# A change to a kernel

A Trainium2 kernel in raw Bass. Each change is traced through the code before it is run; then its result is given, and at the end why.

## The inputs

From the reference program:

~~~python
D_MODEL = 1024
BATCH = 1
SEQ = 512
DEPTH = 2
DEC_BATCH = 8
DEC_SEQ = 4
PAST_LEN = 2048
PAGE_SIZE = 128
SSM_GROUP = 16
N_GROUPS = D_MODEL // SSM_GROUP
SSM_STATE = 64
HEAD_DIM = 64
N_HEADS = D_MODEL // HEAD_DIM
N_KV_HEADS = 4
Q_PER_KV = N_HEADS // N_KV_HEADS
WINDOW = 128
NUM_BUCKETS = 32
MAX_DISTANCE = 128
D_FF = ((8 * D_MODEL // 3 + 127) // 128) * 128
CONV_WIDTH = 3
PLE_DIM = 256
N_A_LAYERS = DEPTH // 2
N_B_LAYERS = DEPTH - N_A_LAYERS
EPS = 1e-6
kernel_name = 'yoco_s5_swa_sink_convffn_step'
~~~

The reference program's inputs, by name, type and shape:

~~~text
x_prompt: float32 [1, 512, 1024]
x_sample: float32 [8, 4, 1024]
state_ssm_re: float32 [1, 8, 64, 64]
state_ssm_im: float32 [1, 8, 64, 64]
state_ffn_conv: float32 [2, 8, 2, 5632]
cache_k_win: float32 [8, 128, 4, 64]
cache_v_win: float32 [8, 128, 4, 64]
p_prompt: float32 [2, 1, 512, 256]
p_sample: float32 [2, 8, 4, 256]
g_mix: float32 [2, 1024]
g_ffn: float32 [2, 1024]
g_ple: float32 [2, 1024]
ssm_lam_re: float32 [1, 64, 64]
ssm_lam_im: float32 [1, 64, 64]
ssm_log_dt: float32 [1, 64]
ssm_b_re: float32 [1, 64, 64, 16]
ssm_b_im: float32 [1, 64, 64, 16]
ssm_c_re: float32 [1, 64, 16, 64]
ssm_c_im: float32 [1, 64, 16, 64]
ssm_d: float32 [1, 1024]
w_glu: float32 [1, 1024, 2048]
b_glu: float32 [1, 2048]
g_kv: float32 [1024]
w_k: float32 [1024, 256]
w_v: float32 [1024, 256]
k_norm: float32 [64]
w_q: float32 [1, 1024, 1024]
q_norm: float32 [1, 64]
sinks: float32 [1, 16]
w_o: float32 [1, 1024, 1024]
rel_bias: float32 [32, 16]
w_up: float32 [2, 1024, 5632]
conv_w: float32 [2, 3, 5632]
conv_b: float32 [2, 5632]
w_down: float32 [2, 2816, 1024]
w_ple_in: float32 [2, 256, 1024]
w_ple_gate: float32 [2, 1024, 1024]
~~~

## The kernel

This version passes the check below. Parts that the changes do not touch are left out, as marked.

~~~python
import math
from contextlib import ExitStack
import numpy as np
import concourse.bass as bass
from concourse import mybir
F32 = mybir.dt.float32
F32R = mybir.dt.float32r
I32 = mybir.dt.int32
ALU = mybir.AluOpType
ACT = mybir.ActivationFunctionType
AX_X = mybir.AxisListType.X
P = 128
D = 1024
KC = D // P
SEQ = 512
NSEQ = 8
STEPS = 4
NTOK = SEQ + NSEQ * STEPS
HT = NTOK // 2
HP = SEQ // 2
HS_ = HT - HP
NBLK = SEQ // STEPS
HB = HT // STEPS
HPB = HP // STEPS
NCOL = NTOK // STEPS
PAIRS = 32
FQ = 4
CG = 16
FF = 2816
FC = FF // P
EXT = 2 + SEQ + NSEQ * (2 + STEPS)
# ... lines 32 to 38 left out
NBUCK = 32
MAXD = 128
PLE = 256
SLOT = 11
EPS = 1e-6
NEG = -1.0e30
BW = 384
# ... lines 46 to 52 stand in the diff
    c[:, C_ID:C_ID + P] = np.eye(P, dtype=np.float32)
    for x in range(BW):
        d = BW - P - 1 - x
        if 0 <= d <= WIN:
            half = NBUCK // 2
            if d < half:
                b = d
# ... lines 60 to 69 left out
    for row in range(P):
        c[row, C_BM + 32 + row // STEPS % RQ] = 1.0
# ... lines 72 to 76 left out
        self.eng, self.sem, self.base, self.k, self.i, self.per = eng, sem, 0, 0, None, 0
    def link(self, ins):
        self.k += 1
        ins.then_inc(self.sem, 1)
        at = self.base + self.k
        self.eng.wait_ge(self.sem, at if self.i is None else self.i * self.per + at)
# ... lines 83 to 89 left out
def build(nc, x_prompt, x_sample, state_ssm_re, state_ssm_im, state_ffn_conv, cache_k_win, cache_v_win,
# ... lines 91 to 95 left out
    with ExitStack() as ctx:
# ... lines 97 to 114 left out
        def sem(name):
            name, _ = shared(name)
            if name not in sems:
                sems[name] = ctx.enter_context(nc.semaphore(name))
            return sems[name]
        def before(name):
            return shared(name)[1]
        base = (nc.sbuf_base + 31) // 32 * 32
        room = (nc.sbuf_usable_end - base) // 32 * 32
        ctx.enter_context(nc.sbuf_tensor("arena", [P, room // 4 - 8], F32))
# ... lines 125 to 133 left out
        H = perm("H", [P, KC, NTOK])
        n_at = perm.at
        NH = perm("NH", [P, KC, NTOK], F32R)
        nl_at = perm.at
        NL = perm("NL", [P, KC, NTOK], F32R)
        RAW = perm("RAW", [P, 2, SLOT, P])
        SPL = perm("SPL", [P, 2, 2, SLOT, P], F32R)
        WK = perm("WK", [P, 4, WKW])
        RSTD = perm("RSTD", [P, NTOK])
# ... lines 143 to 145 left out
        VEC = perm("VEC", [P, V_N])
# ... lines 147 to 150 left out
        TT = RSTD
        SQ = WK[:, 0, 0:NTOK]
        NT = [WK[:, 1, 0:NTOK], WK[:, 2, 0:NTOK]]
        SG = WK[:, 3, 0:NTOK]
        U = nc.alloc_sbuf_tensor_at("U", [P, KC, NTOK], F32, offset=n_at)
        PC = nc.alloc_sbuf_tensor_at("PC", [P, KC, NTOK], F32, offset=nl_at)
        ph1 = Region(perm.at)
        EROT = ph1("EROT", [P, 2, PAIRS, NBLK])
        CAC = ph1("CAC", [P, 5, 2, PAIRS, CG])
        H0 = ph1("H0", [P, 2, NSEQ, PAIRS])
        VSM = ph1("VSM", [P, 2, NSEQ, PAIRS])
        FS = ph1("FS", [P, 2, PAIRS])
# ... lines 163 to 175 stand in the diff
        T1 = WK[:, 2:4, :].rearrange("p a b -> p (a b)")[:, 0:2 * FQ * NBLK]
        YT, ZT = WK[:, 0, 0:NTOK], WK[:, 1, 0:NTOK]
        XS = nc.alloc_sbuf_tensor_at("XS", [P, 5, D], F32, offset=xs_at)
        stg = Region(max(xs_room, xs_at + 5 * D * 4))
        LAMS = stg("LAMS", [64, P])
        VECS = stg("VECS", [V_N, P])
        CPS = stg("CPS", [88, 4, P])
        CS_ = stg("CSTG", [P, 2, 4, P])
# ... lines 184 to 190 stand in the diff
        AH = ff("AH", [P, FC, NTOK], F32R)
        AL = ff("AL", [P, FC, NTOK], F32R)
        PTH = ff("PTH", [P, 2, NTOK], F32R)
        PTL = ff("PTL", [P, 2, NTOK], F32R)
        CSP = ff("CSP", [P, 2 * FC, 2 * NSEQ])
        CT = ff("CT", [P, 2 * FC, 18])
        fst = Region(perm.at)
# ... lines 198 to 202 left out
        FSO = nc.alloc_sbuf_tensor_at("FSO", [PAIRS, 2, P], F32, offset=xs_at)
# ... lines 204 to 206 left out
        QN = at("QN", [P, KC, NTOK])
        KN = at("KN", [P, 2, NTOK])
        VT = at("VT", [P, 2, NTOK])
# ... lines 210 to 232 left out
        ACC = ctx.enter_context(nc.psum_tensor("ACC", [P, 4, 512], F32))
        SS = ctx.enter_context(nc.psum_tensor("SS", [P, 2, 512], F32))
        MI = ctx.enter_context(nc.psum_tensor("MI", [P, 2, 512], F32))
# ... lines 236 to 250 left out
        def _(sp):
            LOAD = [sem("load0"), sem("load1")]
            with nc.allow_non_contiguous_dma(reason="64 small elements"):
                sp.dma_start(IDN[:], consts[:, C_ID:C_ID + P]).then_inc(sem("const_in"), 16)
                sp.dma_start(SEL[:], consts[0:2, C_SEL:C_SEL + P]).then_inc(sem("const_in"), 16)
                sp.dma_start(LAMS[0:32, :], ssm_lam_re[0].rearrange("(q a) s -> q (a s)", a=2)).then_inc(sem("lam_in"), 16)
                sp.dma_start(LAMS[32:64, :], ssm_lam_im[0].rearrange("(q a) s -> q (a s)", a=2)).then_inc(sem("lam_in"), 16)
                sp.dma_start(LD2[:], ssm_log_dt[0].rearrange("(q a) -> a q", a=2)).then_inc(sem("lam_in"), 16)
            for r, src in enumerate((ssm_b_re, ssm_b_im)):
                sp.dma_start(BC[:, r], src[0].rearrange("(q a) s c -> (a s) q c", a=2)).then_inc(sem("b_in"), 16)
            for r, src in enumerate((ssm_c_re, ssm_c_im)):
                for t in range(4):
                    for a in range(2):
                        sp.dma_start(CS_[:, r, t, 64 * a:64 * a + 64],
                                     src[0].rearrange("(t q a) c s -> t a q c s", t=4, a=2)[t, a]).then_inc(sem("c_in"), 16)
            for b in range(4):
                sp.dma_start(XS[:, b, :], x_prompt[0, P * b:P * b + P, :]).then_inc(sem("x_in"), 16)
            sp.dma_start(XS[0:32, 4, :], x_sample.rearrange("b t d -> (b t) d")).then_inc(sem("x_in"), 16)
            for at0, src in ((V_GMIX, g_mix), (V_GFFN, g_ffn), (V_GPLE, g_ple)):
                sp.dma_start(VECS[at0:at0 + 16, :], src.rearrange("l (c p) -> (l c) p", p=P)).then_inc(sem("vec_in"), 16)
            sp.dma_start(VECS[V_GKV:V_GKV + 8, :], g_kv.rearrange("(c p) -> c p", p=P)).then_inc(sem("vec_in"), 16)
            sp.dma_start(VECS[V_D:V_D + 8, :], ssm_d.rearrange("l (c p) -> (l c) p", p=P)).then_inc(sem("vec_in"), 16)
            sp.dma_start(VECS[V_BGLU:V_BGLU + 16, :], b_glu.rearrange("l (c p) -> (l c) p", p=P)).then_inc(sem("vec_in"), 16)
            for row, src in ((V_KN, k_norm.rearrange("(a d) -> a d", a=1)), (V_QN, q_norm)):
                for a in range(2):
                    sp.dma_start(VECS[row:row + 1, 64 * a:64 * a + 64], src).then_inc(sem("vec_in"), 16)
            for r, src in enumerate((state_ssm_re, state_ssm_im)):
                for hf in range(2):
                    sp.dma_start(STS[:, r, hf, :],
                                 src[0].rearrange("b (h q a) s -> h b q (a s)", h=2, a=2)[hf]).then_inc(sem("st_in"), 16)
            for l in range(2):
                sp.dma_start(CPS[0:44, 2 * l, :], conv_b[l].rearrange("(c p) -> c p", p=P)).then_inc(sem("cp_in"), 16)
                sp.dma_start(CPS[44:88, 2 * l, :], conv_w[l, 0].rearrange("(c p) -> c p", p=P)).then_inc(sem("cp_in"), 16)
                sp.dma_start(CPS[0:44, 2 * l + 1, :], conv_w[l, 1].rearrange("(c p) -> c p", p=P)).then_inc(sem("cp_in"), 16)
                sp.dma_start(CPS[44:88, 2 * l + 1, :], conv_w[l, 2].rearrange("(c p) -> c p", p=P)).then_inc(sem("cp_in"), 16)
            def columns(w, c0, n=P):
                return w.rearrange("(k p) n -> p k n", p=P)[:, :, bass.ds(c0, n)]
            def stream(name, parts):
                def turn(i, free):
                    for u in range(2):
                        if free:
                            sp.wait_ge(sem("split_done"), i * 2 + (strip_of(name, u) - 1))
                        todo = parts(i, u)
                        for dst, src in todo:
                            sp.dma_start(dst, src).then_inc(LOAD[u], 64 // len(todo))
# ... lines 296 to 301 stand in the diff
                    with sp.Fori(0, n) as i:
                        turn(i, True)
            def up_parts(l):
                return lambda i, u: [(RAW[:, u, 0:KC, :], columns(w_up[l], i * P + FF * u))]
            def down_parts(l):
                return lambda i, u: [(RAW[:, u, 0:SLOT, :],
                                      w_down[l, SLOT * P * u:SLOT * P * (u + 1), :].rearrange("(k p) n -> p k n", p=P)[:, :, bass.ds(i * P, P)])]
# ... lines 309 to 315 left out
            for s in range(4):
                sp.wait_ge(sem("split_done"), strip_of("kv", s) - 1)
                sp.dma_start(RAW[:, s % 2, 0:KC, :], columns((w_k, w_v)[s // 2], (s % 2) * P)).then_inc(LOAD[s % 2], 64)
            for s in range(8):
                p2, r = s // 4, s % 4
                sp.wait_ge(sem("split_done"), strip_of("q", s) - 1)
                for a in range(2):
                    sp.dma_start(RAW[:, s % 2, 0:KC, HD * a:HD * a + HD],
# ... lines 324 to 332 left out
        def _(pool):
            chain = Chain(pool, sem("pool_chain"))
            LOAD = [sem("load0"), sem("load1")]
            PIN = nc.gpsimd
            chain.link(PIN.memset(ONES[:], 1.0))
            chain.link(PIN.memset(EPSB[:], EPS))
            chain.link(PIN.memset(BONES[0:64, 64:128], 0.0))
            chain.link(PIN.memset(BONES[64:128, 0:64], 0.0))
            chain.link(PIN.memset(BONES[0:64, 0:64], 1.0))
            chain.link(PIN.memset(BONES[64:128, 64:128], 1.0))
            PIN.memset(TIC[:], 0.0).then_inc(sem("ones_set"), 1)
            pool.wait_ge(sem("a_ready"), 1)
            pool.wait_ge(sem("c_turned"), 2)
            def wide(j):
                return PR[:, j, :].unsqueeze(2).to_broadcast([P, PAIRS, CG])
            tab = [TAB[:, j, :].rearrange("p (q c) -> p q c", c=CG) for j in range(2)]
            for i in range(4):
                for o in range(2):
                    chain.link(PIN.tensor_tensor(tab[0], CAC[:, i, 0], wide(A_RE + o), ALU.mult))
                    chain.link(PIN.tensor_tensor(tab[1], CAC[:, i, 1], wide(A_IM - o), ALU.mult))
                    chain.link(PIN.tensor_tensor(CAC[:, i + 1, o], tab[0], tab[1], (ALU.subtract, ALU.add)[o]))
            PIN.memset(TAB[:, 0, 0:1], 0.0).then_inc(sem("ca_ready"), 1)
            pool.wait_ge(sem("x_turned"), KC + 1)
# ... lines 356 to 361 stand in the diff
                pool.wait_ge(LOAD[u], (n - u) * 32 + 64)
                if count:
                    pool.wait_ge(sem("strip_done"), n - 1)
                PIN.tensor_tensor(TIC[:], EPSB[:], EPSB[:], ALU.add)
                PIN.tensor_scalar(hi, RAW[:, u, 0:kt, :], 1.0, 1.0, ALU.mult, ALU.mult).then_inc(sem("high_done"), 1)
                pool.wait_ge(sem("high_done"), n + 1)
                PIN.tensor_tensor(lo, RAW[:, u, 0:kt, :], hi.bitcast(F32), ALU.subtract).then_inc(sem("split_done"), 1)
# ... lines 369 to 377 left out
        def _(pe):
            mm = nc.tensor.matmul
            tr = nc.tensor.transpose
            def turn(out, in_, rows):
                return tr(out, in_, IDN[0:rows, 0:rows])
            pe.wait_ge(sem("const_in"), 32)
            pe.wait_ge(sem("lam_in"), 48)
            turn(SS[:, 0, 0:64], LAMS[:], 64)
            mm(SS[:, 0, 64:96], SEL[:], LD2[:], start=True, stop=True).then_inc(sem("lam_turned"), 1)
# ... lines 387 to 392 left out
            for m in range(KC):
                if m >= 2:
                    pe.wait_ge(sem("x_turned"), m - 1)
                for b in range(4):
                    last = turn(MI[:, m % 2, P * b:P * b + P], XS[:, b, P * m:P * m + P], P)
                last.then_inc(sem("x_made"), 1)
            for m in range(KC):
                last = turn(ACC[:, 0, 32 * m:32 * m + 32], XS[0:32, 4, P * m:P * m + P], 32)
            last.then_inc(sem("x_made"), 1)
            pe.wait_ge(sem("vec_in"), 160)
            turn(SS[:, 1, 0:V_N], VECS[:], V_N).then_inc(sem("vec_made"), 1)
            pe.wait_ge(sem("cp_in"), 128)
            for t in range(4):
                last = turn(ACC[:, 1, 88 * t:88 * t + 88], CPS[:, t, :], 88)
# ... lines 407 to 409 left out
            for r in range(2):
                for h in range(2):
                    last = turn(MI[:, r, P * h:P * h + P], STS[:, r, h, :], P)
            last.then_inc(sem("st_made"), 1)
            def sumsq(name, m, start=False, stop=False):
                pe.wait_ge(sem(name + "_sq"), m + 1 + before(name + "_sq"))
                for h in range(2):
                    last = mm(SS[:, h, 0:HT], ONES[:], SQ[:, HT * h:HT * h + HT], start=start, stop=stop)
                last.then_inc(sem(name + "_summed"), 1)
            pe.wait_ge(sem("ones_set"), 1)
            pe.wait_ge(sem("lam_taken"), 1)
            pe.wait_ge(sem("vec_done"), 1)
# ... lines 422 to 468 stand in the diff
                            rows = slice(32 * q, 32 * q + 32)
# ... lines 470 to 495 stand in the diff
                for h in range(2):
                    last = turn(MI[:, 0, P * (2 * r + h):P * (2 * r + h) + P],
                                VSM[:, r, 4 * h:4 * h + 4, :].rearrange("p b q -> p (b q)"), P)
            last.then_inc(sem("fs_turned"), 1)
            def product(u, out, kt, k0, xh, xl, start, stop, w0=0, ready=None):
                for k in range(kt):
                    if ready:
                        pe.wait_ge(sem(ready), k0 + k + 1 + before(ready))
                    for n, (w, x) in enumerate(((0, xh), (0, xl), (1, xh))):
                        for h in range(2):
                            last = mm(out[:, h, :], SPL[:, u, w, w0 + k, :], x[:, k0 + k, HT * h:HT * h + HT],
# ... lines 507 to 516 left out
            pe.wait_ge(sem("v_taken"), KC)
            glu(0, ready="z_split", free=False)
            glu(1)
            pe.wait_ge(sem("y_taken"), KC)
# ... lines 521 to 613 left out
            mm(MI[0:16, 0, 0:BW], RB[:], OHB[:], start=True, stop=True).then_inc(sem("rb_made"), 1)
# ... lines 615 to 769 left out
            for b in range(5):
                if b >= 2:
                    pe.wait_ge(sem("y_done"), b - 1)
                for m in range(KC):
                    if b < 4:
                        src = H[:, m, HT * (b // 2) + P * (b % 2):HT * (b // 2) + P * (b % 2) + P]
# ... lines 776 to 780 left out
        def _(act):
            chain = Chain(act, sem("act_chain"))
            A = nc.scalar.activation
            def copy(out, in_, **kw):
                return A(out, in_, ACT.Copy, **kw)
            def store(dst, src):
                act.dma_start(dst, src).then_inc(sem("out"), 16)
                outs[0] += 16
            def square(name, m, src, first=False, count=None):
# ... lines 790 to 792 left out
                A(SQ, src, ACT.Square).then_inc(sem(name + "_sq"), 1)
            def root(name):
                act.wait_ge(sem(name + "_summed"), KC + before(name + "_summed"))
                A(halves(RSTD[:]), SS[:, :, 0:HT], ACT.Sqrt, bias=EPSB[:], scale=1.0 / D).then_inc(sem(name + "_root"), 1)
            def high(name, dst):
                with act.Fori(0, KC // 2) as i:
                    for u in range(2):
                        act.wait_ge(sem(name + "_nt"), i * 2 + (u + 1) + before(name + "_nt"))
                        copy(dst[:, i * 2 + u, :], NT[u]).then_inc(sem(name + "_high"), 1)
            for r in range(2):
                act.wait_ge(sem("c_made"), r + 1)
                copy(CAC[:, 0, r].rearrange("p q c -> p (q c)"), ACC[:, 2 + r, :]).then_inc(sem("c_turned"), 1)
            for m in range(KC):
                act.wait_ge(sem("x_made"), m + 1)
                copy(halves(H[:, m, :])[:, :, 0:HP], MI[:, m % 2, :].rearrange("p (h t) -> p h t", h=2)).then_inc(sem("x_turned"), 1)
            act.wait_ge(sem("x_made"), KC + 1)
            copy(H[:].rearrange("p m (h t) -> p m h t", h=2)[:, :, :, HP:HT],
                 ACC[:, 0, 0:256].rearrange("p (m h t) -> p m h t", m=KC, h=2)).then_inc(sem("x_turned"), 1)
            act.wait_ge(sem("x_turned"), KC + 1)
            act.wait_ge(sem("vec_made"), 1)
            copy(VEC[:], SS[:, 1, 0:V_N]).then_inc(sem("vec_done"), 1)
            act.wait_ge(sem("cp_made"), 1)
            copy(CP[:].rearrange("p l v c -> p (l v c)"), ACC[:, 1, 0:352]).then_inc(sem("vec_done"), 1)
            act.wait_ge(sem("st_made"), 1)
            for r in range(2):
                copy(H0[:, r].rearrange("p b (h q) -> p h b q", h=2),
                     MI[:, r, 0:256].rearrange("p (h b q) -> p h b q", h=2, b=NSEQ)).then_inc(sem("h0_done"), 1)
            for m in range(KC):
                if m:
                    act.wait_ge(sem("n0_summed"), m + before("n0_summed"))
                A(SQ, H[:, m, :], ACT.Square).then_inc(sem("n0_sq"), 1)
# ... lines 824 to 831 stand in the diff
                for r in range(2):
                    d = dst[:, :, r, :].rearrange("p i (q a c) -> p i a q c", q=FQ, a=2)
                    s_ = CAC[:, i0:i0 + n, r, FQ * f:FQ * f + FQ, :]
# ... lines 835 to 842 stand in the diff
            expand_b(0)
# ... lines 844 to 852 stand in the diff
                    act.wait_ge(sem("z_split"), f)
                A(ZT, YT, ACT.Gelu_apprx_tanh).then_inc(sem("gelu_done"), 1)
                act.wait_ge(sem("gelu_done"), f + 1)
                copy(NH[:, f, :], ZT).then_inc(sem("z_high"), 1)
            for f in range(KC):
# ... lines 858 to 891 stand in the diff
                    gelu(f - 1)
            gelu(KC - 1)
            act.wait_ge(sem("fs_turned"), 1)
            copy(FSO[:].rearrange("q r n -> q (r n)"), MI[0:PAIRS, 1, 0:256])
            copy(VSO[:].rearrange("p r h n -> p (r h n)"), MI[:, 0, :]).then_inc(sem("fs_out"), 1)
            act.wait_ge(sem("fs_out"), 1)
            for r, (dp, ds_) in enumerate(((ssm_re_p, ssm_re_s), (ssm_im_p, ssm_im_s))):
# ... lines 899 to 908 left out
            def gate(i):
                act.wait_ge(sem("strip_done"), i * 2 + 2)
                act.wait_ge(sem("glu_taken0"), i)
                A(halves(SG), acc(1), ACT.Sigmoid, bias=VEC[:, bass.ds(i + (V_BGLU + KC), 1)]).then_inc(sem("glu_taken1"), 1)
            act.wait_ge(sem("strip_done"), 2)
            act.wait_ge(sem("z_split"), KC)
            A(halves(SG), acc(1), ACT.Sigmoid, bias=VEC[:, V_BGLU + KC:V_BGLU + KC + 1]).then_inc(sem("glu_taken1"), 1)
            gate(1)
            square("n1", 0, H[:, 0, :], True)
# ... lines 918 to 921 left out
            def up(l):
# ... lines 923 to 930 left out
                copy(PTH[:].rearrange("p c (h t) -> p c h t", h=2)[:, :, :, HP:HT],
                     ACC[:, 3, 0:64].rearrange("p (c h t) -> p c h t", c=2, h=2)).then_inc(sem("p_high%d" % l), 1)
                root(norm)
                high(norm, NH)
                def body(i, start=False):
                    for u, what in enumerate(("_gate", "_val")):
# ... lines 937 to 941 left out
                        copy(E[:, 2 + SEQ:EXT].rearrange("p (h b s) -> p h b s", h=2, s=6)[:, :, :, 2:6],
                             acc(u)[:, :, HP:HT].rearrange("p h (b t) -> p h b t", t=STEPS)).then_inc(sem(name + what), 1)
# ... lines 944 to 992 left out
            with nc.allow_non_contiguous_dma(reason="a few small vectors"):
                act.dma_start(SNK[:], sinks.to_broadcast([P, 16])).then_inc(sem("snk_in"), 16)
# ... lines 995 to 999 left out
            act.dma_start(bias_rows, RBR[:].unsqueeze(1).to_broadcast([16, P, BW])).then_inc(sem("rows_out"), 16)
# ... lines 1001 to 1008 left out
            for b in range(NSEQ):
                for k in range(KVH):
                    act.dma_start(SBT[16 * b:16 * b + 16, k, :], window(RQ * k, RQ * k + RQ, STEPS, WIN + STEPS)).then_inc(sem("sbt_in"), 16)
            high("xq", XQH)
            def head_square(n):
                src = KN[:, n, :] if n < 2 else QN[:, n - 2, :]
                if n:
                    act.wait_ge(sem("head_summed"), n)
                A(SQ, src, ACT.Square).then_inc(sem("head_sq"), 1)
            def head_root(n):
# ... lines 1019 to 1021 left out
                A(halves(SG), SS[:, :, 0:HT], ACT.Sqrt, bias=EPSB[:], scale=1.0 / HD).then_inc(sem("head_root"), 1)
# ... lines 1023 to 1072 left out
            def take_out(g):
# ... lines 1074 to 1077 left out
                copy(NH[rows, 4 * (kv // 2):4 * (kv // 2) + 4, tok:tok + P],
                     SS[rows, g % 2, :].rearrange("p (r t) -> p r t", r=4)).then_inc(sem("att_high"), 1)
# ... lines 1080 to 1112 left out
            for b in range(5):
# ... lines 1114 to 1117 left out
                copy(YS[0:rows, b % 2, :].rearrange("p (a n) -> p a n", a=2),
                     ACC[0:rows, 2 * (b % 2):2 * (b % 2) + 2, :]).then_inc(sem("y_done"), 1)
                act.wait_ge(sem("y_done"), b + 1)
                dst = y_prompt[0, P * b:P * b + P, :] if b < 4 else y_sample.rearrange("b t d -> (b t) d")
                act.dma_start(dst, YS[0:rows, b % 2, :]).then_inc(sem("y_out%d" % (b % 2)), 16)
# ... lines 1123 to 1125 left out
        def _(dve):
            chain = Chain(dve, sem("dve_chain"))
# ... lines 1128 to 1130 left out
            cp = nc.vector.tensor_copy
            def STT(out, in0, scalar, in1, op0, op1):
                return nc.vector.scalar_tensor_tensor(out=out, in0=in0, scalar=scalar, in1=in1, op0=op0, op1=op1)
            M_, A_, S_ = ALU.mult, ALU.add, ALU.subtract
            def pr(j):
                return PR[:, j, :]
# ... lines 1137 to 1139 left out
            cp(pr(X0), SS[:, 0, 64:96]).then_inc(sem("lam_taken"), 1)
# ... lines 1141 to 1154 left out
            def times(o_re, o_im, a_re, a_im, b_re, b_im):
                link(T(pr(X4), a_re, b_re, M_))
                link(T(pr(X5), a_im, b_im, M_))
                link(T(pr(X6), a_re, b_im, M_))
                link(T(pr(X7), a_im, b_re, M_))
                link(T(o_re, pr(X4), pr(X5), S_))
                link(T(o_im, pr(X6), pr(X7), A_))
# ... lines 1162 to 1180 left out
            link(T(pr(X5), pr(X5), pr(X1), A_))
            link(STT(pr(X6), pr(X5), -1.0, pr(X5), M_, ALU.max))
            link(TS(pr(X7), pr(X6), -1.0, 1.0, M_, A_))
            link(TS(pr(X6), pr(X6), -1.0, 2.0, M_, A_))
            link(T(pr(X6), pr(X6), pr(X5), M_))
            link(T(pr(X5), pr(X4), pr(X7), M_))
            link(T(pr(X8), pr(X3), pr(X6), M_))
            link(T(pr(C1), pr(X5), pr(X8), S_))
            link(T(pr(X5), pr(X3), pr(X7), M_))
            link(T(pr(X8), pr(X4), pr(X6), M_))
            link(T(pr(S1), pr(X5), pr(X8), A_))
            link(T(pr(A_RE), pr(MAG), pr(C1), M_))
            T(pr(A_IM), pr(MAG), pr(S1), M_).then_inc(sem("a_ready"), 1)
            dve.wait_ge(sem("a_ready"), 1)
            link(T(pr(X0), pr(LR), pr(LR), M_))
            link(T(pr(X1), pr(LI), pr(LI), M_))
            link(T(pr(X0), pr(X0), pr(X1), A_))
            link(nc.vector.reciprocal(pr(X0), pr(X0)))
            link(TS(pr(X1), pr(A_RE), 1.0, None, S_))
            link(T(pr(X2), pr(X1), pr(LR), M_))
            link(T(pr(X3), pr(A_IM), pr(LI), M_))
            link(T(pr(X2), pr(X2), pr(X3), A_))
            link(T(pr(F_RE), pr(X2), pr(X0), M_))
            link(T(pr(X2), pr(A_IM), pr(LR), M_))
            link(T(pr(X3), pr(X1), pr(LI), M_))
            link(T(pr(X2), pr(X2), pr(X3), S_))
            link(T(pr(F_IM), pr(X2), pr(X0), M_))
            times(pr(A2_RE), pr(A2_IM), pr(A_RE), pr(A_IM), pr(A_RE), pr(A_IM))
# ... lines 1209 to 1220 stand in the diff
                return x.rearrange("p (f q c) -> p f q c", f=KC, q=FQ)
            bc = [BC[:, r].rearrange("p (f q) c -> p f q c", q=FQ) for r in range(2)]
            te = [four(TE[:, j, 0:512]) for j in range(2)]
            for k in range(4):
                src = bc if k == 0 else [pc(k - 1, 0), pc(k - 1, 1)]
                re, im = (F_RE, F_IM) if k == 0 else (A_RE, A_IM)
                for o in range(2):
                    link(T(te[0], src[0], wide((re, im)[o]), M_))
                    link(T(te[1], src[1], wide((im, re)[o]), M_))
                    last = T(pc(k, o), te[0], te[1], (S_, A_)[o])
                    if k == 3 and o == 1:
# ... lines 1232 to 1261 stand in the diff
                last = nc.vector.memset(HSV[:, par, :, :, 0:1], 0.0)
                link(last)
            nc.vector.memset(TIC2[:], 0.0).then_inc(sem("e_ready"), 1)
# ... lines 1265 to 1292 stand in the diff
                    for q in range(FQ):
                        last = nc.vector.tensor_tensor_scan(
                            t1[:, r, NBLK * q:NBLK * q + NBLK], PR[:, R4, FQ * f + q:FQ * f + q + 1].to_broadcast([P, NBLK]),
                            v[:, r, NBLK * q:NBLK * q + NBLK], 0.0, M_, A_)
                link(last)
                link(T(v, t1, e[0], M_))
                link(T(t2, t1, e[1], M_))
                if f >= 2:
                    dve.wait_ge(sem("y_made"), f - 1)
                for r in range(2):
                    a = V[:, r]
                    b = T2[:, 1 - r]
                    op = (S_, A_)[r]
                    T(HSV[:, par, r, :, 1:HPB], a[:, :, 0:HPB - 1], b[:, :, 0:HPB - 1], op)
                    T(HSV[:, par, r, :, HB:HB + HPB], a[:, :, HPB - 1:NBLK - 1], b[:, :, HPB - 1:NBLK - 1], op)
# ... lines 1308 to 1319 stand in the diff
            for f in range(KC):
                scan(f)
                if f:
                    skip(f - 1)
            a4 = [pr(j).unsqueeze(1).to_broadcast([P, NSEQ, PAIRS]) for j in (A4_RE, A4_IM)]
            tv = [V[:, j].rearrange("p q c -> p (q c)")[:, 0:NSEQ * PAIRS].rearrange("p (b q) -> p b q", b=NSEQ) for j in range(2)]
            for r in range(2):
                link(T(tv[0], H0[:, 0], a4[r], M_))
                link(T(tv[1], H0[:, 1], a4[1 - r], M_))
                link(T(tv[0], tv[0], tv[1], (S_, A_)[r]))
# ... lines 1330 to 1335 left out
            with dve.Fori(0, KC) as i:
                dve.wait_ge(sem("strip_done"), i * 2 + 2)
                dve.wait_ge(sem("glu_taken1"), i + 1)
                STT(halves(NT[0]), acc(0), VEC[:, bass.ds(i + V_BGLU, 1)], halves(SG), A_, M_).then_inc(sem("glu_taken0"), 1)
                dve.wait_ge(sem("glu_taken0"), i + 1)
                T(H[:, i, :], H[:, i, :], NT[0], A_).then_inc(sem("n1_h"), 1)
                dve.wait_ge(sem("n1_h"), i + 1 + before("n1_h"))
            def normalize(name, g0, lo, hi, done):
                def chunk(m, u, later=True):
                    if later:
                        dve.wait_ge(sem(done), m - 1 + before(done))
                    STT(NT[u], H[:, m, :], VEC[:, bass.ds(m + g0, 1)] if later else VEC[:, g0 + m:g0 + m + 1], RSTD[:],
                        M_, M_).then_inc(sem(name + "_nt"), 1)
                def rest(m, u):
                    dve.wait_ge(sem(name + "_high"), m + 1 + before(name + "_high"))
                    T(lo[:, m, :], NT[u], hi[:, m, :].bitcast(F32), S_).then_inc(sem(done), 1)
# ... lines 1352 to 1360 left out
            def up(l):
# ... lines 1362 to 1375 left out
                def body(i, start=False):
                    for u, what in enumerate(("_gate", "_val")):
# ... lines 1378 to 1388 left out
                        STT(C, E[:, 0:CONV], col(1), C, M_, A_).then_inc(sem(name + ("_cg", "_cv")[u]), 1)
# ... lines 1390 to 1395 left out
                    T(halves(TT[:])[:, :, HP:HT].rearrange("p h (b t) -> p h b t", t=STEPS), smp(2), smp(3), M_).then_inc(sem(name + "_prod"), 1)
                    dve.wait_ge(sem(name + "_high"), i + 1 + before(name + "_high"))
                    T(AL[:, i, :], TT[:], AH[:, i, :].bitcast(F32), S_).then_inc(sem(name + "_low"), 1)
# ... lines 1399 to 1403 left out
            def add_chunks(stage, norm, per):
                with dve.Fori(0, KC // 2) as i:
                    for u in range(2):
                        dve.wait_ge(sem("strip_done"), i * (2 * per) + (first[stage] + per * (u + 1)))
                        T(halves(H[:, i * 2 + u, :]), acc(u), halves(H[:, i * 2 + u, :]), A_).then_inc(sem(norm + "_h"), 1)
            def ple(l):
# ... lines 1410 to 1413 left out
                with dve.Fori(0, KC) as i:
# ... lines 1415 to 1417 left out
                    T(H[:, i, :], H[:, i, :], NT[0], A_).then_inc(sem(nxt + "_h"), 1)
# ... lines 1419 to 1429 left out
            for n in range(10):
# ... lines 1431 to 1433 left out
                if n < 2:
                    STT(row, row, VEC[:, g:g + 1], SG, M_, M_).then_inc(sem("head_done"), 1)
                else:
                    STT(row, row, VEC[:, g:g + 1], SG, M_, M_).then_inc(sem("head_done"), 1)
# ... lines 1438 to 1470 left out
            def rest(g):
# ... lines 1472 to 1475 left out
                T(NL[rows, 4 * (kv // 2):4 * (kv // 2) + 4, tok:tok + P], SS[rows, g % 2, :].rearrange("p (r t) -> p r t", r=4),
                  NH[rows, 4 * (kv // 2):4 * (kv // 2) + 4, tok:tok + P].bitcast(F32), S_).then_inc(sem("att_taken"), 1)
# ... lines 1478 to 1489 left out
            for kv in range(KVH):
                rows = slice(HD * (kv % 2), HD * (kv % 2) + HD)
                for h in range(2):
                    dst = (slice(4 * (kv // 2), 4 * (kv // 2) + 4), slice(HT * h + HP, HT * h + HT))
# ... lines 1494 to 1502 left out
            cp(HSMP[:].rearrange("p m (h t) -> p m h t", h=2),
               H[:].rearrange("p m (h t) -> p m h t", h=2)[:, :, :, HP:HT]).then_inc(sem("hsmp"), 1)
# ... lines 1505 to 1526 left out
~~~

## The check

Each version is built for the chip and then run in the instruction-level simulator with its race detector on. The run must end, and the outputs must be finite and agree with the reference within bounds. A version can fail by a data race, a semaphore race, a deadlock, NaN or inf, wrong values, a read of memory that it has not written, or a refusal by the build. The simulator fills memory that was never written with NaN and refuses most reads of bytes that still belong to an earlier tile. The race detector takes semaphore waits and drains, with what follows from them, as order. Queue order serves between TensorE's matmuls and transposes, except in the row-tile case below; on another engine it does not order a compute instruction's write after an earlier compute instruction's read, whatever the distance. It also counts as data races, when nothing orders them, two engines on one PSUM bank and 32-partition quadrant, reads included; two matmuls from different row tiles of one tiling mode into one bank and quadrant; and two Pool instructions in which different Q7 cores both read or both write the same 16 partitions, the cores being counted from each operand's start partition. A wait on an engine's compute instruction covers its earlier compute instructions. Most reads of SBUF or PSUM bytes last written under another tensor's name are refused, padding included.

## Change 1, to the kernel above

~~~diff
--- before.py
+++ after.py
@@ -46,7 +46,8 @@
 C_ID, C_OH, C_BM, C_SEL, C_W = 0, 128, 128 + BW, 164 + BW, 292 + BW
 (LR, LI, DT, A_RE, A_IM, C1, S1, R4, E_RE, E_IM, MAG, X0, X1, X2, X3, X4, X5, X6, X7, X8, F_RE, F_IM,
  A2_RE, A2_IM, A4_RE, A4_IM, KI) = range(27)
-PRN_ = 27
+TURNS = 27
+PRN_ = TURNS + 3 * 7
 V_GMIX, V_GFFN, V_GPLE, V_GKV, V_D, V_BGLU, V_KN, V_QN, V_N = 0, 16, 32, 48, 56, 64, 80, 81, 82
 def constants():
     c = np.zeros((P, C_W), np.float32)
@@ -163,13 +164,14 @@
         PRN = PRN_
         PR = ph1("PR", [P, PRN, PAIRS])
         xs_at = ph1.at
-        BT = ph1("BT", [P, 8, 2, P])
-        PBD = ph1("PBD", [P, 8, P])
+        BT = ph1("BT", [P, FQ, 2, P])
+        PBD = ph1("PBD", [P, FQ, 2, 4, 32])
         CBD = ph1("CBD", [P, 4, 2, P])
         C0BD = ph1("C0BD", [P, 2, P])
         KM = ph1("KM", [P, 2, 4, P])
+        TB = ph1("TB", [P, 2, 2, 8, NBLK // 2])
         xs_room = ph1.at
-        UF = ph1("UF", [P, 2, NTOK])
+        UZ = ph1("UZ", [P, 2, FQ, NCOL])
         V = ph1("V", [P, 2, FQ, NBLK])
         T2 = ph1("T2", [P, 2, FQ, NBLK])
         HSV = ph1("HSV", [P, 2, 2, FQ, NCOL])
@@ -184,7 +186,7 @@
         STS = stg("STS", [P, 2, 2, P])
         BC = stg("BC", [P, 2, PAIRS, CG])
         TAB = stg("TAB", [P, 2, 512])
-        TE = stg("TE", [P, 2, 1024])
+        TE = stg("TE", [P, 2, 512])
         LD2 = stg("LD2", [2, PAIRS])
         SEL = stg("SEL", [2, P])
         ff = Region(perm.at)
@@ -296,6 +298,15 @@
                 n = dict(order)[name] // 2
                 if name == "glu":
                     turn(0, False)
+                    sp.wait_ge(sem("e_ready"), 1)
+                    for f in range(KC):
+                        sp.wait_ge(sem("u_ready"), f + 1)
+                        if f >= 2:
+                            sp.wait_ge(sem("v_made"), f - 1)
+                        for j in range(STEPS):
+                            for q in range(FQ):
+                                sp.dma_start(UZ[32 * j:32 * j + 32, f % 2, q, :],
+                                             U[32 * q:32 * q + 32, f, NCOL * j:NCOL * j + NCOL]).then_inc(sem("uz_in%d" % (f % 2)), 16)
                     with sp.Fori(1, n) as i:
                         turn(i, True)
                 else:
@@ -356,6 +367,24 @@
             for t in (BT, PBD, CBD, C0BD):
                 chain.link(PIN.memset(t[:], 0.0))
             PIN.memset(KM[:], 0.0).then_inc(sem("zeros_set"), 1)
+            pool.wait_ge(sem("turns_in"), 1)
+            PIN.memset(EROT[:, 0, :, 0:1], 1.0)
+            chain.link(PIN.memset(EROT[:, 1, :, 0:1], 0.0))
+            for g in range(PAIRS // 8):
+                pairs = slice(8 * g, 8 * g + 8)
+                for lv in range(7):
+                    m = 2 ** lv
+                    for r in range(2):
+                        by = PR[:, TURNS + 3 * lv + r:TURNS + 3 * lv + r + 2, pairs].unsqueeze(3).to_broadcast([P, 2, 8, m])
+                        last = PIN.tensor_tensor(TB[:, r, :, :, 0:m],
+                                                 EROT[:, r, pairs, 0:m].unsqueeze(1).to_broadcast([P, 2, 8, m]), by, ALU.mult)
+                    chain.link(last)
+                    PIN.tensor_tensor(EROT[:, 0, pairs, m:2 * m], TB[:, 0, 0, :, 0:m], TB[:, 1, 0, :, 0:m], ALU.subtract)
+                    last = PIN.tensor_tensor(EROT[:, 1, pairs, m:2 * m], TB[:, 0, 1, :, 0:m], TB[:, 1, 1, :, 0:m], ALU.add)
+                    if lv < 6:
+                        chain.link(last)
+                last.then_inc(sem("turns_ready"), 1)
+                pool.wait_ge(sem("turns_ready"), g + 1)
             def split(name, i, u, kt, count):
                 n = i * 2 + strip_of(name, u)
                 hi, lo = SPL[:, u, 0, 0:kt, :], SPL[:, u, 1, 0:kt, :]
@@ -422,47 +451,49 @@
             for m in range(KC):
                 sumsq("n0", m, m == 0, m == KC - 1)
             Y = SS[:].rearrange("p a (i n) -> p (a i) n", i=2)
-            def prep(f, par, early=False):
+            KAT = 2 * NCOL
+            def prep(f):
                 pe.wait_ge(sem("pbd_ready"), f + 1)
-                if not early:
-                    pe.wait_ge(sem("bt_a"), f)
-                    pe.wait_ge(sem("bt_d"), f)
-                for j in range(8):
-                    last = turn(MI[:, j // 4, P * (j % 4):P * (j % 4) + P], PBD[:, j, :], P)
+                if f:
+                    pe.wait_ge(sem("bt_done"), f)
+                for q in range(FQ):
+                    for r in range(2):
+                        last = turn(MI[:, q // 2, P * (2 * (q % 2) + r):P * (2 * (q % 2) + r) + P],
+                                    PBD[:, q, r].rearrange("p j c -> p (j c)"), P)
                 last.then_inc(sem("p_turned"), 1)
-            def kernels(f, wait_y=True):
-                if wait_y:
-                    pe.wait_ge(sem("y_taken"), f - 1)
+            def inputs(f):
+                pe.wait_ge(sem("c0_ready"), f + 1)
+                if f:
+                    pe.wait_ge(sem("v_taken"), f)
+                    pe.wait_ge(sem("k_done"), f)
+                    pe.wait_ge(sem("vsm_done"), f)
                 for q in range(FQ):
                     rows = slice(32 * q, 32 * q + 32)
                     for t in range(4):
                         for r in range(2):
-                            last = mm(SS[rows, 0, 32 * t:32 * t + 32], PBD[:, 2 * t + r, rows], C0BD[:, r, rows],
+                            last = mm(ACC[rows, 0, KAT + 32 * t:KAT + 32 * t + 32], PBD[:, q, r, 3 - t, :], C0BD[:, r, rows],
                                       start=r == 0, stop=r == 1, skip_group_check=True)
                 last.then_inc(sem("k_made"), 1)
-            def inputs(f, par, early=False):
-                pe.wait_ge(sem("bt_a"), f + 1)
-                pe.wait_ge(sem("bt_d"), f + 1)
-                pe.wait_ge(sem("uf_ready"), f + 1)
-                if not early:
-                    pe.wait_ge(sem("v_taken"), f)
+                pe.wait_ge(sem("bt_done"), f + 1)
+                pe.wait_ge(sem("uz_in%d" % (f % 2)), 16 * FQ * STEPS * (f // 2 + 1))
                 for q in range(FQ):
-                    rows = slice(64 * (q // 2), 64 * (q // 2) + 64)
                     for r in range(2):
-                        for j in range(STEPS):
-                            last = mm(ACC[:, q, NCOL * r:NCOL * r + NCOL], BT[rows, 2 * (3 - j) + r, q % 2, :],
-                                      UF[rows, par, j:NTOK:STEPS], start=j == 0, stop=j == 3, skip_group_check=True)
+                        last = mm(ACC[:, q, NCOL * r:NCOL * r + NCOL], BT[:, q, r, :], UZ[:, f % 2, q, :],
+                                  start=True, stop=True, skip_group_check=True)
                 last.then_inc(sem("v_made"), 1)
-            def outputs(f, par, early=False):
+            def outputs(f):
+                par = f % 2
                 pe.wait_ge(sem("k_done"), f + 1)
                 pe.wait_ge(sem("cbd_ready"), f + 1)
                 pe.wait_ge(sem("h_ready"), f + 1)
                 pe.wait_ge(sem("h0_placed"), f + 1)
-                if not early:
+                if f:
                     pe.wait_ge(sem("y_taken"), f)
+                else:
+                    pe.wait_ge(sem("n0_root"), 1 + before("n0_root"))
                 for i in range(STEPS):
                     for j in range(i + 1):
-                        mm(Y[:, i, 0:NCOL], KM[:, par, i - j, :], UF[:, par, j:NTOK:STEPS], start=j == 0, stop=False,
+                        mm(Y[:, i, 0:NCOL], KM[:, par, i - j, :], U[:, f, NCOL * j:NCOL * j + NCOL], start=j == 0, stop=False,
                            skip_group_check=True)
                     for r in range(2):
                         for q in range(FQ):
@@ -470,26 +501,12 @@
                             last = mm(Y[rows, i, 0:NCOL], CBD[:, i, r, rows], HSV[:, par, r, q, :], start=False,
                                       stop=r == 1, skip_group_check=True)
                 last.then_inc(sem("y_made"), 1)
-            prep(0, 0, True)
-            pe.wait_ge(sem("n0_root"), 1 + before("n0_root"))
-            pe.wait_ge(sem("c0_ready"), 1)
-            kernels(0, False)
-            inputs(0, 0, True)
-            prep(1, 1)
-            pe.wait_ge(sem("c0_ready"), 2)
-            pe.wait_ge(sem("k_done"), 1)
-            kernels(1, False)
-            inputs(1, 1)
-            pe.wait_ge(sem("k_done"), 2)
-            outputs(0, 0, True)
-            for f in range(2, KC):
-                prep(f, f % 2)
-                pe.wait_ge(sem("c0_ready"), f + 1)
-                kernels(f)
-                inputs(f, f % 2)
-                pe.wait_ge(sem("k_done"), f + 1)
-                outputs(f - 1, (f - 1) % 2)
-            outputs(KC - 1, 1)
+            for f in range(KC):
+                prep(f)
+                inputs(f)
+                if f:
+                    outputs(f - 1)
+            outputs(KC - 1)
             pe.wait_ge(sem("fs_ready"), 1)
             for r in range(2):
                 turn(MI[0:PAIRS, 1, P * r:P * r + P], FS[:, r, :], P)
@@ -824,8 +841,8 @@
             act.wait_ge(sem("ones_set"), 1)
             root("n0")
             def expand_b(f):
-                src = PC[:, f, 0:512].rearrange("p (j q c) -> p j q c", j=8, q=FQ)
-                dst = PBD[:].rearrange("p j (q a c) -> p j a q c", q=FQ, a=2)
+                src = PC[:, f, 0:512].rearrange("p (x c) -> p x c", c=CG)
+                dst = PBD[:].rearrange("p q r j (a c) -> p (q r j) a c", a=2)
                 copy(dst[0:64, :, 0], src[0:64])
                 copy(dst[64:128, :, 1], src[64:128]).then_inc(sem("pbd_ready"), 1)
             def expand_c(f, i0, n, dst, name):
@@ -835,8 +852,6 @@
                     copy(d[0:64, :, 0], s_[0:64], scale=1.0 - 2.0 * r)
                     last = copy(d[64:128, :, 1], s_[64:128], scale=1.0 - 2.0 * r)
                 last.then_inc(sem(name), 1)
-            def place_u(f):
-                copy(UF[:, f % 2, :], U[:, f, :]).then_inc(sem("uf_ready"), 1)
             C0V = C0BD[:].rearrange("p (i r) c -> p i r c", i=1)
             act.wait_ge(sem("zeros_set"), 1)
             act.wait_ge(sem("pc_ready"), 1)
@@ -844,9 +859,7 @@
             act.wait_ge(sem("ca_ready"), 1)
             expand_c(0, 0, 1, C0V, "c0_ready")
             expand_c(0, 1, 4, CBD[:], "cbd_ready")
-            act.wait_ge(sem("u_ready"), KC)
             act.wait_ge(sem("e_ready"), 1)
-            place_u(0)
             def gelu(f):
                 act.wait_ge(sem("y_taken"), f + 1)
                 if f:
@@ -858,34 +871,32 @@
                 act.wait_ge(sem("p_turned"), f + 1)
                 if f:
                     act.wait_ge(sem("v_made"), f)
-                for q in range(2):
+                for h in range(2):
+                    last = copy(BT[:, 2 * h:2 * h + 2].rearrange("p q r s -> p (q r s)"), MI[:, h, :])
+                last.then_inc(sem("bt_done"), 1)
+                act.wait_ge(sem("k_made"), f + 1)
+                if f + 1 < KC:
+                    expand_b(f + 1)
+                    expand_c(f + 1, 0, 1, C0V, "c0_ready")
+                act.wait_ge(sem("v_made"), f + 1)
+                if f >= 2:
+                    act.wait_ge(sem("y_made"), f - 1)
+                for q in range(FQ):
                     rows = slice(32 * q, 32 * q + 32)
-                    last = copy(BT[rows, :, q % 2, :], MI[rows].rearrange("p a (j s) -> p (a j) s", j=4))
-                last.then_inc(sem("bt_a"), 1)
-                act.wait_ge(sem("v_made"), f + 1)
-                if f:
-                    act.wait_ge(sem("h_ready"), f)
+                    last = copy(KM[rows, f % 2, :, rows],
+                                ACC[rows, 0, 2 * NCOL:2 * NCOL + P].rearrange("p (t c) -> p t c", t=4))
+                last.then_inc(sem("k_done"), 1)
                 for r in range(2):
                     src = ACC[:, :, NCOL * r:NCOL * r + NCOL].rearrange("p q (h c) -> p q h c", h=2)
-                    copy(V[:, r].rearrange("p q (h c) -> p q h c", h=2), src[:, :, :, 0:HPB])
                     for h in range(2):
                         last = copy(VSM[:, r, 4 * h:4 * h + 4, FQ * f:FQ * f + FQ].rearrange("p b q -> p q b"),
                                     src[:, :, h, HPB:HB])
-                last.then_inc(sem("v_taken"), 1)
-                if f >= 2:
-                    act.wait_ge(sem("y_made"), f - 1)
+                last.then_inc(sem("vsm_done"), 1)
                 for r in range(2):
                     for h in range(2):
                         last = copy(HSV[:, f % 2, r].rearrange("p q (h c) -> p q h c", h=2)[:, :, h, HPB:HB],
                                     H0[:, r, 4 * h:4 * h + 4, FQ * f:FQ * f + FQ].rearrange("p b q -> p q b"))
                 last.then_inc(sem("h0_placed"), 1)
-                if f + 1 < KC:
-                    act.wait_ge(sem("k_made"), f + 1)
-                    expand_b(f + 1)
-                    expand_c(f + 1, 0, 1, C0V, "c0_ready")
-                    if f:
-                        act.wait_ge(sem("y_made"), f)
-                    place_u(f + 1)
                 if f:
                     act.wait_ge(sem("y_made"), f)
                     expand_c(f, 1, 4, CBD[:], "cbd_ready")
@@ -1209,12 +1220,9 @@
             times(pr(A4_RE), pr(A4_IM), pr(A2_RE), pr(A2_IM), pr(A2_RE), pr(A2_IM))
             link(T(pr(R4), pr(MAG), pr(MAG), M_))
             link(T(pr(R4), pr(R4), pr(R4), M_))
-            times(pr(E_RE), pr(E_IM), pr(C1), pr(S1), pr(C1), pr(S1))
-            times(pr(E_RE), pr(E_IM), pr(E_RE), pr(E_IM), pr(E_RE), pr(E_IM))
             dve.wait_ge(sem("b_in"), 32)
             def pc(k, r):
-                o = (2 * k + r) * FQ * CG
-                return PC[:, :, o:o + FQ * CG].rearrange("p f (q c) -> p f q c", c=CG)
+                return PC[:, :, 0:FQ * 8 * CG].rearrange("p f (q x c) -> p f q x c", q=FQ, x=8)[:, :, :, 4 * r + 3 - k, :]
             def wide(j):
                 return pr(j).rearrange("p (f q) -> p f q", q=FQ).unsqueeze(3).to_broadcast([P, KC, FQ, CG])
             def four(x):
@@ -1232,30 +1240,27 @@
                         last.then_inc(sem("pc_ready"), 1)
                     else:
                         link(last)
+            tw = [pr(TURNS + j) for j in range(2)]
+            times(tw[0], tw[1], pr(C1), pr(S1), pr(C1), pr(S1))
+            times(tw[0], tw[1], tw[0], tw[1], tw[0], tw[1])
+            link(cp(pr(TURNS + 2), tw[0]))
+            for lv in range(1, 7):
+                t = TURNS + 3 * lv
+                T(PR[:, X4:X4 + 2, :], PR[:, t - 3:t - 1, :], PR[:, t - 3:t - 1, :], M_)
+                link(T(pr(X6), pr(t - 3), pr(t - 2), M_))
+                T(pr(t), pr(X4), pr(X5), S_)
+                T(pr(t + 2), pr(X4), pr(X5), S_)
+                link(T(pr(t + 1), pr(X6), pr(X6), A_))
+            cp(pr(X0), pr(X4)).then_inc(sem("turns_in"), 1)
             def reciprocal_root(name):
                 dve.wait_ge(sem(name + "_root"), 1 + before(name + "_root"))
                 link(nc.vector.reciprocal(RSTD[:], RSTD[:]))
             dve.wait_ge(sem("vec_done"), 2)
             reciprocal_root("n0")
             for m in range(KC):
-                STT(U[:, m, :], H[:, m, :], VEC[:, V_GMIX + m:V_GMIX + m + 1], RSTD[:], M_, M_).then_inc(sem("u_ready"), 1)
-            link(nc.vector.memset(EROT[:, 0, :, 0:1], 1.0))
-            link(nc.vector.memset(EROT[:, 1, :, 0:1], 0.0))
-            m = 1
-            while m < NBLK:
-                npair = min(PAIRS, 1024 // m)
-                for q0 in range(0, PAIRS, npair):
-                    def sl(r, a):
-                        return EROT[:, r, q0:q0 + npair, a:a + m]
-                    def tw(j):
-                        return PR[:, j, q0:q0 + npair].unsqueeze(2).to_broadcast([P, npair, m])
-                    t = [TE[:, j, 0:npair * m].rearrange("p (q c) -> p q c", c=m) for j in range(2)]
-                    for o in range(2):
-                        link(T(t[0], sl(0, 0), tw((E_RE, E_IM)[o]), M_))
-                        link(T(t[1], sl(1, 0), tw((E_IM, E_RE)[o]), M_))
-                        link(T(sl(o, m), t[0], t[1], (S_, A_)[o]))
-                times(pr(E_RE), pr(E_IM), pr(E_RE), pr(E_IM), pr(E_RE), pr(E_IM))
-                m *= 2
+                STT(U[:, m, :].rearrange("p (i c) -> p c i", i=STEPS), H[:, m, :].rearrange("p (c i) -> p c i", i=STEPS),
+                    VEC[:, V_GMIX + m:V_GMIX + m + 1], RSTD[:].rearrange("p (c i) -> p c i", i=STEPS),
+                    M_, M_).then_inc(sem("u_ready"), 1)
             dve.wait_ge(sem("h0_done"), 2)
             dve.wait_ge(sem("ca_ready"), 1)
             for par in range(2):
@@ -1265,28 +1270,22 @@
             dve.wait_ge(sem("e_ready"), 1)
             def scan(f):
                 par = f % 2
-                dve.wait_ge(sem("p_turned"), f + 1)
-                if f:
-                    dve.wait_ge(sem("v_made"), f)
-                for q in range(2, 4):
-                    rows = slice(32 * q, 32 * q + 32)
-                    last = cp(BT[rows, :, q % 2, :], MI[rows].rearrange("p a (j s) -> p (a j) s", j=4))
-                last.then_inc(sem("bt_d"), 1)
-                dve.wait_ge(sem("k_made"), f + 1)
-                if f >= 2:
-                    dve.wait_ge(sem("y_made"), f - 1)
-                for q in range(FQ):
-                    rows = slice(32 * q, 32 * q + 32)
-                    last = cp(KM[rows, par, :, rows], SS[rows, 0, 0:P].rearrange("p (t c) -> p t c", t=4))
-                last.then_inc(sem("k_done"), 1)
-                dve.wait_ge(sem("v_taken"), f + 1)
                 t1 = T1.rearrange("p (r q c) -> p r (q c)", r=2, q=FQ)
                 t2 = T2[:].rearrange("p r q c -> p r (q c)")
                 v = V[:].rearrange("p r q c -> p r (q c)")
                 e = [EROT[:, r, FQ * f:FQ * f + FQ, :].rearrange("p q c -> p (q c)").unsqueeze(1).to_broadcast([P, 2, FQ * NBLK])
                      for r in range(2)]
-                link(T(t1, v, e[0], M_))
-                link(T(t2, v, e[1], M_))
+                dve.wait_ge(sem("v_made"), f + 1)
+                dve.wait_ge(sem("vsm_done"), f + 1)
+                if f % 2 == 0:
+                    dve.wait_ge(sem("turns_ready"), f // 2 + 1)
+                for j, dst in enumerate((T1.rearrange("p (r x) -> p r x", r=2), t2)):
+                    for r in range(2):
+                        last = T(dst[:, r].rearrange("p (q h c) -> p q h c", q=FQ, h=2),
+                                 ACC[:, :, NCOL * r:NCOL * r + NCOL].rearrange("p q (h c) -> p q h c", h=2)[:, :, :, 0:HPB],
+                                 EROT[:, j, FQ * f:FQ * f + FQ, :].rearrange("p q (h c) -> p q h c", h=2), M_)
+                last.then_inc(sem("v_taken"), 1)
+                dve.wait_ge(sem("v_taken"), f + 1)
                 link(T(v[:, 0], t1[:, 0], t2[:, 1], A_))
                 link(T(v[:, 1], t1[:, 1], t2[:, 0], S_))
                 for r in range(2):
@@ -1308,12 +1307,12 @@
                     last = T(FS[:, r, FQ * f:FQ * f + FQ], a[:, :, NBLK - 1], b[:, :, NBLK - 1], op)
                 last.then_inc(sem("h_ready"), 1)
                 dve.wait_ge(sem("h_ready"), f + 1)
-            YV = SS[:].rearrange("p a (i n) -> p (a i) n", i=2)[:, :, 0:NCOL].rearrange("p i c -> p c i")
+            YV = SS[:].rearrange("p a (i n) -> p (a i) n", i=2)[:, :, 0:NCOL]
             def skip(f):
                 dve.wait_ge(sem("y_made"), f + 1)
                 if f:
                     dve.wait_ge(sem("gelu_done"), f)
-                STT(YT.rearrange("p (c i) -> p c i", i=STEPS), U[:, f, :].rearrange("p (c i) -> p c i", i=STEPS),
+                STT(YT.rearrange("p (c i) -> p i c", i=STEPS), U[:, f, :].rearrange("p (i c) -> p i c", i=STEPS),
                     VEC[:, V_D + f:V_D + f + 1], YV, M_, A_).then_inc(sem("y_taken"), 1)
                 dve.wait_ge(sem("z_high"), f + 1)
                 T(NL[:, f, :], ZT, NH[:, f, :].bitcast(F32), S_).then_inc(sem("z_split"), 1)
~~~

### Trace

1. Hunks in order.
- PR grows from 27 to 48 rows (TURNS).
- ph1: BT and PBD reshaped, TB added, UF replaced by UZ.
- TE halved, so LD2 and SEL move.
- SP: 16 DMAs U→UZ per f; e_ready, u_ready, v_made, uz_in0/1.
- Pool builds EROT through TB; turns_in, turns_ready.
- PE prep/inputs/outputs: kernels go to ACC bank 0 from column KAT, one matmul per (q,r).
- ACT: expand_b relaid, place_u and the u_ready wait removed, BT and KM copies moved here; bt_done, k_done, vsm_done.
- DVE: pc relaid, TURNS table, U written step-major, scan reads ACC directly, skip relaid.

2. Sizes. NCOL=136, NBLK=128, HB=68, HPB=64, KAT=272; the kernel columns are 272..399, inside bank 0. Per partition: PR +2688 B, BT 8192→4096, PBD 4096, TB +8192, UF 4352 = UZ 2·4·136·4 = 4352. From xs_at, xs_room sits at 4096+4096+4096+1024+4096+8192 = 25600, previously 21504, both above XS's 20480. stg starts 6784 B higher and TE shrinks 4096. The total cannot be formed from the printed lines.

3. Aliases. Does TB overlap live data? It lies at 17408..25600, over XS (0..20480) and below stg. Pool waits `x_turned` KC+1 before the memsets and the TB writes; that count covers ACT copies that waited for all x transposes. Each level writes `TB[:, r, :, :, 0:m]` before reading it. UZ starts at 25600, where stg starts (LAMS, VECS, CPS, CSTG, roughly 6.9 KB ahead of STS). SP waits `e_ready`, which DVE raises after lam_taken, `vec_done` 2, `h0_done` 2 and `ca_ready` (after c_turned). All staging readers under UZ are done.

4. UZ DMAs. At f=0,1 no earlier reader exists. At f=2 `v_made`≥1 covers the PE reads of slot 0. PE waits uz_in0 at 256·(f//2+1): 16 DMAs × 16 = 256 per f, a full count. Can f=2's increments fill f=0's wait? They issue only after v_made≥1, which follows that wait. At f=7: uz_in1≥1024, issued after v_made≥6. Rows 32j of UZ hold step j for pair q. The overwrite of NH (aliasing U) in gelu(f) waits y_taken f+1, which follows y_made f+1 and v_made f+1, hence the DMA reads of U[:, f].

5. U read by PE in outputs(f) without a u_ready wait: `h_ready` f+1 comes from DVE after all STTs, and uz_in waits precede it in PE order. Ordered.

6. Pool EROT loop, g=0. Two memsets, the second linked; the wait covers both. lv=0: two products into TB[:,0], TB[:,1], link; the subtract and add write different r of EROT, link. The link also orders the next TB write after these reads. At lv=6, m=64 fills TB's last dim of 64 and EROT 64..127; `turns_ready` g+1 is waited before g+1. Unlinked neighbours all start at partition 0, so each core keeps its own 16 partitions, and their writes are disjoint. Operands are SBUF with three free dims. Values: `by` at r=0 is (re, im), at r=1 is (im, re copy); re·re − im·im and re·im + im·re are right. Old EROT readers and TE uses: `te` takes 0:512 only.

7. DVE TURNS table. `times` reads all four inputs into X4..X7 before writing, each linked. The first `times` follows the unlinked pc_ready instruction, but touches only X4 and reads C1. Level lv: squares into X4:X5, X6 linked; t, t+2, t+1 with the last linked, which orders the next X4 write. The closing `cp(pr(X0), pr(X4))` follows a link. Level 0 is angle ×4, level lv squares it, matching the removed loop. scan waits turns_ready f//2+1: f=6 needs 4, covering pairs 24..31.

8. Layout of B. pc(k,r) index is q·8+4r+3−k, so PBD slot j holds power 3−j; kernels take slot 3−t = power t, as before. Transposed PBD[:,q,r] gives rows (j,a,c), landing at bank q//2, column 128(2(q%2)+r), which the copy `BT[:, 2h:2h+2]` reads as (q r s). Step j meets power 3−j as in the old code. expand_b shapes are 32×16 on both sides; the off-diagonal halves stay zero from the memset.

9. ACC bank 0. Kernel groups: per quadrant q, t runs start/stop pairs in sequence; each `start` clears bits of a finished group only. The Trainium skill, PSUM — Partial Sum Buffer, states that first_mm clears bits, not data, so the later V matmuls with start=True leave columns 272..399 readable. All matmuls have K=128, one row tile. Engines on the bank: PE writes in inputs(f) after v_taken f (DVE), k_done f and vsm_done f (ACT). ACT reads after v_made f+1. DVE reads after vsm_done f+1, which covers the KM copies. ACT's next ACC read waits v_made f+2, which follows v_taken f+1. At f=0 the earlier ACT readers of ACC precede the instruction raising c0_ready. All four banks are serial.

10. MI. prep(f) waits bt_done f; ACT is the only reader. At f=0, pbd_ready follows ACT's H0 copies. The final fs turns wait fs_ready; bt_done 8 was waited in inputs(7).

11. SBUF rewrites on ACT. BT(f) waits v_made f. PBD and C0BD(f+1) wait p_turned f+1 and k_made f+1. KM and HSV sample columns of slot f%2 wait y_made f−1. CBD waits y_made f. CAC and e_ready waits stay.

12. DVE scan. t1 and T2 are written straight after the previous scan's `h_ready` wait, which covers their readers; V is rewritten after the v_taken self-wait. T1 is WK rows 2:4, YT/ZT rows 0,1, so no clash with gelu. j=0 gives t1=v·e0, j=1 gives t2=v·e1, as before; one PSUM input each. VSM reaches DVE through vsm_done 8. With the KM wait gone, `y_made` f−1 remains before the HSV writes.

13. SS. outputs(0) waits n0_root; outputs(f) waits y_taken f. Y[:, i] is bank i//2, columns 256(i%2); the group for i finishes before i+1 starts. skip maps U (i c) and YV (i c) to YT (c i). SQ aliases YT, last read before n0_summed.

14. Deadlock? PE: prep0, inputs0, prep1, inputs1, outputs0. ACT f=0 raises bt_done 1, pbd 2, c0 2, k_done 1, vsm 1, h0 1. inputs1 needs v_taken 1 from scan0, which needs v_made 1, vsm 1, turns_ready 1: available. ACT f=1 waits y_made 1 late; outputs0 needs h_ready 1. gelu(0) needs y_taken 1 from skip0, after scan1, which needs vsm 2, already raised. prep2 needs pbd 3, raised in ACT f=1 early. inputs2 needs bt_done 3 after gelu(0): skip0 needs only y_made 1 to raise y_taken 1, and its later wait on z_high 1 is met by gelu(0). scan2 needs y_made 1. Pool's splits follow turns_ready, and SP's stream resumes after v_made 6 with no dependence backward. No cycle appears.

15. Weighing. No unordered pair, ambiguous count or wrong index was found. The riskiest new access is ACC bank 0 shared by PE, ACT and DVE, closed by `dve.wait_ge(sem("vsm_done"), f + 1)` and the three waits in inputs; next is UZ over the staging area, closed by `sp.wait_ge(sem("e_ready"), 1)`. The space total stays unverified. The forecast is a pass.

Verdict before the run: it passes the check (chance of passing: 66 in 100).

### Result

The version passed the check.

## Why change 1 passed

A near version failed with a data race:

~~~text
PsumBankConflict: PSUM bank conflict (core 0): DVE READ(ACC) and the earlier Activation READ(ACC) both use PSUM bank 0, partitions 0-31, and nothing orders them: the earlier instruction is Activation instruction #50 and engine DVE is only synchronized with Activation instructions through #36.
Prior Instruction I-6345 : ACT Activation out=[dt.float32@VSM_69_set+384:[[512, 128], [1, 4], [32, 4]]] in=[dt.float32@ACC_set+268:[[2048, 128], [512, 4], [1, 4]], 0, 1, 0] func=ActivationFunctionType.Copy  update:S[vsm_done]++1
[cut]
~~~

From that version to this one:

~~~diff
--- before.py
+++ after.py
@@ -1277,4 +1277,5 @@
                      for r in range(2)]
                 dve.wait_ge(sem("v_made"), f + 1)
+                dve.wait_ge(sem("vsm_done"), f + 1)
                 if f % 2 == 0:
                     dve.wait_ge(sem("turns_ready"), f // 2 + 1)
~~~

The weak place is ACC, now read by two engines. At f=0 both ACT and DVE are released by `v_made` 1. ACT then copies KM out of bank 0 and VSM out of all four banks, while DVE's new `T(...)` in scan reads the same banks directly. Before the change, ACT copied ACC into V and DVE read V in SBUF after `v_taken`.

The rule comes from the check and from the Trainium skill, PSUM — Partial Sum Buffer: two engines on one bank and quadrant collide, read against read and at disjoint columns included. The message agrees with it.

`dve.wait_ge(sem("vsm_done"), f + 1)` closes this. Its increment sits on ACT's last ACC read of the trip, so it covers the KM copies too.

The near version lacks that wait. I-6345 reads ACC at 268 = 136 + 68 + 64 and writes VSM at 384 = 256 + 128: the copy for r=1, h=1, f=0, which carries `vsm_done`. DVE was synchronized only through Activation #36, and this copy is #50. The DVE side is not named; it is likely the first multiply of scan(0). DVE's columns stop at 267, so the bytes are disjoint and only the bank is shared. Neither version was run on the chip.

The trace in hindsight. Step 9 decided it: "DVE reads after vsm_done f+1", named again in step 15 as the riskiest access; the near version's run confirms that line is needed.

Step 3, "roughly 6.9 KB ahead of STS", is false: LAMS 512 + VECS 512 + CPS 2048 + CSTG 4096 = 7168 B. Step 7, "touches only X4 and reads C1", holds for the first instruction alone; that `times` writes X4 to X7, both `tw` rows, and reads S1 too. Step 6, "Operands are SBUF with three free dims", holds for the two products alone; the subtract and the add have two, `pairs` and `m`. None of these alters a finding.

Step 3's offsets and its CSTG readers, and step 14's SP stream, rested on left-out lines. The pass settles the space total left open in steps 2 and 15.

To carry over. When a change drops a PSUM-to-SBUF copy and lets a second engine read PSUM directly, list every engine still reading each bank and quadrant. Check that one of the two readers waits, directly or through what follows from other waits, on the other reader's last access, since a shared wait on the matmul orders neither reader against the other.
